# A change to a kernel

A Trainium2 kernel in Tile. Each change is traced through the code before it is run; then its result is given, and at the end why.

## The inputs

From the reference program:

~~~python
D_MODEL = 1024
BATCH = 1
SEQ = 512
DEPTH = 1
CHUNK = 64
EPS = 1e-6
POOL_WINDOWS = (2, 4, 8, 16)
POOL_WIDTH = D_MODEL
POOL_GROUP = POOL_WIDTH // len(POOL_WINDOWS)
LRU_WIDTH = D_MODEL
LRU_BLOCKS = 16
LRU_BLOCK = LRU_WIDTH // LRU_BLOCKS
CONV_WIDTH = 4
LRU_C = 8.0
SB_HEADS = 8
SB_HEAD_DIM = 128
SB_WIDTH = SB_HEADS * SB_HEAD_DIM
Q_BLOCK = 128
N_BRANCH = 3
IN_COLS = POOL_WIDTH + LRU_WIDTH + 3 * SB_WIDTH + N_BRANCH * D_MODEL
D_FF = ((8 * D_MODEL + 3 * 256 - 1) // (3 * 256)) * 256
DEPTH_2 = 2
HEAD_DIM = 64
MOBA_HEADS = 8
MOBA_BLOCK = 256
MOBA_TOPK = 3
MOBA_QCHUNK = 16
DIFF_HEADS = 4
DIFF_HEAD_DIM = 64
DIL_HEADS = 8
DIL_CONFIGS = ((128, 1), (512, 4), (2048, 16))
DIL_BLOCK = 128
MLA_HEADS = 4
MLA_Q_RANK = 256
MLA_KV_RANK = 128
MLA_NOPE_DIM = 128
MLA_ROPE_DIM = 64
MLA_V_DIM = 128
ROPE_THETA = 10000.0
REL_BUCKETS = 32
REL_MAX_DIST = 1024
N_BIAS_HEADS = MOBA_HEADS + DIFF_HEADS + DIL_HEADS
D_FF_2 = 2816
CONV_WIDTH_2 = 3
NEG = -1e30
def setup_inputs(seed=0):
    out = dict(first_inputs(seed))
    for name, value in second_inputs(seed + 1).items():
        if name != "x":
            out[name + "_2"] = value
    return out
def setup_inputs(seed=0):
    import zlib
    import numpy as np
    out = dict(_drawn_inputs(seed))
    spreads = {}
    factors = {'norm_mix': 3.035,
     'b_gate': 8.0,
     'b_rg': 8.0,
     'b_ig': 8.0,
     'q_norm': 8.0,
     'k_norm': 8.0,
     'norm_ffn': 3.776,
     'even_norm1_2': 4.173,
     'diff_subln_2': 5.131,
     'odd_norm1_2': 8.0,
     'mla_q_norm_2': 8.0,
     'mla_kv_norm_2': 8.0,
     'ffn_norm_2': 3.43,
     'ffn_conv_b_2': 4.972}
    for name, (base, spread) in spreads.items():
        noise = np.random.default_rng([zlib.crc32(name.encode()), seed]).standard_normal(out[name].shape)
        drawn = base * np.exp(spread * noise) if base else spread * noise
        out[name] = __import__('jax').numpy.asarray(drawn.astype(out[name].dtype))
    for name, factor in factors.items():
        out[name] = (out[name] * factor).astype(out[name].dtype)
    return out
~~~

## The kernel

This version passes the check below. Parts that the changes do not touch are left out, as marked.

~~~python
from contextlib import ExitStack
import numpy as np
import concourse.bass as bass
import concourse.tile as tile
from concourse import mybir
F32 = mybir.dt.float32
F32R = mybir.dt.float32r
BF16 = mybir.dt.bfloat16
AF = mybir.ActivationFunctionType
OP = mybir.AluOpType
PSUM = bass.MemoryType.PSUM
S = 512
# ... lines 13 to 16 left out
RL = 640
DMA_MAX = 2048
PARAMS = [
    ("norm_mix", 8), ("b_gate", 24), ("pool_scale", 8), ("conv_w", 32), ("conv_b", 8), ("b_rg", 8),
# ... lines 21 to 40 left out
class Unit:
    def __init__(self, key, xs, evac, mode="cm", share=None, c0=0):
        self.key, self.xs, self.evac, self.mode = key, xs, evac, mode
        self.share, self.c0 = share, c0
        self.w = None
        self.ps = None
# ... lines 47 to 51 left out
def col(w, k0, nk, c0, nc):
    return (w, k0, nk, c0, nc)
class Program:
    def __init__(self):
        self.steps = []
        self.keys = []
        self.begun = []
    def fn(self, f):
        self.steps.append(("fn", f))
    def load(self, u):
        if u.share is None:
            self.keys.append(u.key)
    def mm(self, u, ks):
        self.steps.append(("mm", u, list(ks)))
    def ev(self, u):
        self.steps.append(("ev", u))
    def dense(self, u, mid=()):
        self.load(u)
        self.mm(u, range(u.key[2]))
        for f in mid:
            self.fn(f)
        self.ev(u)
    def ready(self, u):
        if u.next == 0 and u not in self.begun:
            self.begun.append(u)
            self.load(u)
        self.steps.append(("ready", u))
    def rest(self, u):
        if u not in self.begun:
            self.load(u)
        self.steps.append(("rest", u))
        self.ev(u)
    def stagger(self, us, late=1):
        for u in us:
            self.load(u)
            self.mm(u, range(u.key[2] - late))
        for u in us:
            self.mm(u, range(u.key[2] - late, u.key[2]))
            self.ev(u)
def groups_of(keys):
    out = []
    for i, key in enumerate(keys):
        n = key[2] * key[4]
        if out and out[-1][1] + n <= DMA_MAX:
            out[-1][0].append(i)
            out[-1][1] += n
        else:
            out.append([[i], n])
    return out
class K:
    def __init__(self, tc, ctx, ap):
        self.tc, self.nc, self.ap = tc, tc.nc, ap
        self.T = {}
        self.n = 0
        self.ctx = ctx
    def pools(self):
# ... lines 108 to 115 stand in the diff
        ctx.enter_context(tc.manual_schedule())
    def slot(self, dt=F32):
        self.n += 1
        return self.slot_p.tile([128, 512], dt, tag="slot", name=f"slot{self.n}")
    def tiny(self):
        self.n += 1
        return self.tiny_p.tile([128, 4], F32, tag="tiny", name=f"tiny{self.n}")
    def psum(self):
        self.n += 1
        return self.ps_p.tile([128, 512], F32, tag="ps", name=f"ps{self.n}")
    def par(self, name, i):
        o = POFF[name] + i
        return self.par_t[:, o:o + 1]
    def tables(self):
        self.nc.scalar.preload_act_table_set("natural_log_exp_and_others")
    def plan(self, keys):
        self.keys = keys
        self.groups = groups_of(keys)
        self.offs = []
        o = 0
        for _, n in self.groups:
            self.offs.append(o)
            o += 128 * n
        self.where = {}
        for g, (idx, _) in enumerate(self.groups):
            c = 0
            for i in idx:
                self.where[i] = (g, c)
                c += keys[i][2] * keys[i][4]
        self.next_dma = 0
        self.next_split = 0
# ... lines 147 to 152 stand in the diff
            n = self.groups[g][1]
            t = self.raw_p.tile([128, DMA_MAX], F32, tag="raw", name=f"raw{g}")
            src = self.ap["w"][self.offs[g]:self.offs[g] + 128 * n].rearrange("(p n) -> p n", p=128)
            self.nc.sync.dma_start(out=t[:, :n], in_=src)
            self.raw[g] = t
# ... lines 158 to 164 stand in the diff
            n = self.keys[i][2] * self.keys[i][4]
            w = self.raw[g][:, c:c + n]
# ... lines 167 to 181 stand in the diff
        return (h[:, :nk * n].rearrange("p (k n) -> p k n", k=nk),
                lo[:, :nk * n].rearrange("p (k n) -> p k n", k=nk))
    def emit(self, prog):
        for st in prog.steps:
            if st[0] == "fn":
                st[1]()
            elif st[0] == "mm":
                self.emit_mm(st[1], st[2])
            elif st[0] == "ready":
                u, have = st[1], st[1].xs()
                k = u.next
                while k < u.key[2] and u.key[1] + k in have:
                    k += 1
                if k > u.next or u.w is None:
                    self.emit_mm(u, range(u.next, k))
                u.next = k
            elif st[0] == "rest":
                self.emit_mm(st[1], range(st[1].next, st[1].key[2]))
# ... lines 200 to 205 stand in the diff
            if u.share is None:
                u.w = u.piece = self.take(u.key)
            else:
                u.w = u.share.piece
        wh, wl = u.w
        nk = u.key[2]
        xs = u.xs()
        if u.mode == "cm":
            if u.ps is None:
                u.ps = self.psum()
            for k in ks:
                xh, xl = xs[u.key[1] + k]
                for a, b, f in ((wh, xh, 0), (wh, xl, 1), (wl, xh, 2)):
                    nc.tensor.matmul(u.ps, a[:, k, u.c0:u.c0 + 128], b, start=(k == 0 and f == 0),
                                     stop=(k == nk - 1 and f == 2))
        else:
            first, last, hold = u.mode
            if first:
                hold.extend(self.psum() for _ in range(4))
            u.ps = hold
            for k in ks:
                xh, xl = xs[u.key[1] + k]
                for t in range(4):
                    tt = slice(128 * t, 128 * t + 128)
                    for a, b, f in ((xh, wh, 0), (xh, wl, 1), (xl, wh, 2)):
                        nc.tensor.matmul(hold[t], a[:, tt], b[:, k, :],
                                         start=(first and k == 0 and f == 0),
                                         stop=(last and k == nk - 1 and f == 2))
    def hl_flipped(self, src):
        nc = self.nc
        h, lo = self.slot(F32R), self.slot(F32R)
        nc.scalar.copy(tiled(h), flipped(src))
        nc.vector.tensor_tensor(tiled(lo), flipped(src), tiled(h.bitcast(F32)), op=OP.subtract)
        return h, lo
    def hl(self, src, scale=None):
        nc = self.nc
        h, lo = self.slot(F32R), self.slot(F32R)
        if scale is None:
            nc.scalar.copy(h, src)
            nc.vector.tensor_tensor(lo, src, h.bitcast(F32), op=OP.subtract)
        else:
            nc.scalar.activation(h, src, AF.Copy, scale=scale)
            nc.vector.scalar_tensor_tensor(lo, src, scale, h.bitcast(F32), op0=OP.mult, op1=OP.subtract)
        return h, lo
# ... lines 250 to 252 left out
    def norm_tile(self, x, g):
        nc = self.nc
        self.T["xg"].append(self.hl(x, g))
        sq = self.slot()
        nc.scalar.activation(sq, x, AF.Square)
        if self.T["acc"] is None:
# ... lines 259 to 262 left out
    def rsqrt(self, ps, out, n):
        self.nc.scalar.activation(out, ps, AF.Ln, scale=-1.0 / n, bias=self.eps[:out.shape[0]])
        self.nc.scalar.activation(out, out, AF.Exp, scale=-0.5)
        return out
    def norm_end(self, tok=False, n=1024, acc="acc", rs="rs"):
        nc = self.nc
        ps = self.psum()
        nc.tensor.matmul(ps, self.nones, self.T[acc], start=True, stop=True)
        self.T[rs] = self.rsqrt(ps, self.slot(), n)
        if tok:
            self.norm_tok(n, acc, rs)
        self.T[acc] = None
# ... lines 275 to 280 left out
    def norm_tok(self, n, acc, rs):
        nc = self.nc
        pt = self.psum()
# ... lines 284 to 290 left out
    def mul_rs(self, ps, rs="rs", c=None):
        o = self.slot()
        if c is None:
            self.nc.vector.tensor_tensor(o, ps, self.T[rs], op=OP.mult)
        else:
            self.nc.vector.scalar_tensor_tensor(o, ps, c, self.T[rs], op0=OP.mult, op1=OP.mult)
        return o
    def setup(self):
        nc, ap = self.nc, self.ap
        self.T["x"] = []
        for k in range(8):
            x = self.slot()
            nc.sync.dma_start(out=x, in_=ap["x"][128 * k:128 * k + 128, :])
            self.T["x"].append(x)
            if k == 0:
                self.par_t = self.const.tile([128, NPAR], F32, name="par_t")
                nc.scalar.dma_start(out=self.par_t, in_=ap["par"])
# ... lines 308 to 310 left out
        ct = self.const.tile([128, 640], F32, name="ct")
# ... lines 312 to 314 left out
        self.invpos = self.const.tile([128, 64], F32, name="invpos")
        nc.scalar.dma_start(out=self.invpos, in_=ap["con"][:, COFF["invpos"]:COFF["invpos"] + 64])
        self.eps = self.const.tile([128, 1], F32, name="eps")
        nc.vector.memset(self.eps, EPS)
        self.ident_b = self.const.tile([128, 128], BF16, name="ident_b")
        self.mask_b = self.const.tile([128, 128], BF16, name="mask_b")
        nc.gpsimd.tensor_copy(self.ident_b, self.ident)
        nc.gpsimd.tensor_copy(self.mask_b, msk)
    def small_params(self):
        nc = self.nc
        self.small = self.const.tile([128, 12], F32, name="small")
# ... lines 326 to 330 left out
        nc.scalar.activation(t, t, AF.Ln, bias=1.0)
# ... lines 332 to 334 left out
        nc.vector.tensor_scalar(sm[:, 8:9], self.par("q_norm", 0), 128.0 ** -0.5, None, op0=OP.mult)
        self.gates_w = {}
        for nm in ("w_rg", "w_ig"):
            ts = []
            for half in range(2):
                g = self.slot()
                nc.gpsimd.memset(g, 0.0)
                gv = g.rearrange("p (k c) -> p k c", k=4)
                src = self.ap[nm].rearrange("(k b) i j -> b i k j", b=2)
                for b in range(2):
                    nc.scalar.dma_start(out=gv[64 * b:64 * b + 64, :, 64 * b:64 * b + 64],
                                        in_=src[b, :, 4 * half:4 * half + 4, :])
                ts.append(gv)
            self.gates_w[nm] = ts
    def lru_conv(self, k):
        def f(ps):
            nc = self.nc
            u = self.mul_rs(ps)
            xc = self.slot()
            cw = lambda j: self.par("conv_w", 8 * j + k)
            nc.scalar.activation(xc, u, AF.Identity, scale=cw(3), bias=self.par("conv_b", k))
# ... lines 356 to 361 left out
    def lru_gates(self, k):
        nc = self.nc
        xc = self.T.pop(("xc", k))
        pr, pi = self.psum(), self.psum()
        nc.tensor.matmul(pr, self.gates_w["w_rg"][k // 4][:, k % 4, :], xc, start=True, stop=True)
        nc.tensor.matmul(pi, self.gates_w["w_ig"][k // 4][:, k % 4, :], xc, start=True, stop=True)
        t, i = self.slot(), self.slot()
        nc.scalar.activation(t, pr, AF.Sigmoid, bias=self.par("b_rg", k))
        nc.scalar.activation(i, pi, AF.Sigmoid, bias=self.par("b_ig", k))
        nc.scalar.activation(t, t, AF.Tanh, scale=self.small[:, k:k + 1])
        nc.gpsimd.tensor_tensor(i, i, xc, op=OP.mult)
        self.T["lru", k] = (t, i)
    def lru_q(self, k):
        nc = self.nc
        t, i = self.T["lru", k]
        q = self.slot()
        nc.vector.tensor_scalar(q, t, 1.0, None, op0=OP.add)
        nc.vector.reciprocal(q, q)
        nc.gpsimd.tensor_tensor(i, i, q, op=OP.mult)
        self.T["lru", k] = (t, i, q)
    def lru_sqrt(self, k):
        t = self.T["lru", k][0]
        self.nc.scalar.activation(t, t, AF.Sqrt)
    def lru_scan(self, k):
        nc = self.nc
        t, i, q = self.T.pop(("lru", k))
        nc.vector.scalar_tensor_tensor(i, t, 2.0, i, op0=OP.mult, op1=OP.mult)
        nc.vector.tensor_scalar(q, q, 2.0, -1.0, op0=OP.mult, op1=OP.add)
        h = self.slot()
        nc.vector.tensor_tensor_scan(h, q, i, 0.0, op0=OP.mult, op1=OP.add)
        self.T.setdefault("yl", {})[k] = self.hl(h)
    def pool_evac(self, k):
        def f(ps):
            nc = self.nc
            u = self.mul_rs(ps)
            w = 2 ** (k // 2 + 1)
            s, d = u, 1
            while d < w:
                n = self.slot()
                nc.vector.tensor_copy(n[:, :d], s[:, :d])
                nc.vector.tensor_tensor(n[:, d:], s[:, d:], s[:, :S - d], op=OP.add)
                s, d = n, 2 * d
            p = self.slot()
            nc.vector.scalar_tensor_tensor(p[:, w:], s[:, w:], 1.0 / w, u[:, w:],
                                           op0=OP.mult, op1=OP.subtract)
            g = k // 2
            nc.vector.tensor_tensor(p[:, :w], s[:, :w], self.invpos[:, 16 * g:16 * g + w], op=OP.mult)
            nc.vector.tensor_tensor(p[:, :w], p[:, :w], u[:, :w], op=OP.subtract)
            self.T.setdefault("pp", {})[k] = self.hl(p)
        return f
    def pool_mix_unit(self, g, j, first=None):
        def ev(ps):
# ... lines 414 to 424 stand in the diff
            nc = self.nc
            g = self.T.pop(("gate", br, d))
            nc.vector.tensor_tensor(g, ps, g, op=OP.mult)
            if ("m", d) in self.T:
                nc.gpsimd.tensor_tensor(g, g, self.T["m", d], op=OP.add)
            self.T["m", d] = g
            if then:
                then(d)
        return Unit(col(("w_branch", br), 0, 8, 128 * d, 128), lambda: self.T[y], ev)
    def tok_units(self, w, c0, name, xs, rs="rs", nk=8, step=2):
        hold = []
        us = []
        def ev(last):
            def f(ps):
                if not last:
                    return
                vs = []
                for t in range(4):
                    v = self.slot()
                    self.nc.scalar.activation(v, hold[t], AF.Copy, scale=self.T[rs + "t"][:, 2 * t:2 * t + 1])
                    vs.append(v)
                self.T[name] = vs
                hold.clear()
            return f
        for k in range(0, nk, step):
            last = k + step >= nk
            us.append(Unit(col(w, k, step, c0, 512), xs, ev(last), mode=(k == 0, last, hold)))
        return us
    def sb_unit(self, which, h):
        c0 = 2048 + (1024 if which == "k" else 0) + 128 * h
        def ev(ps):
            q = self.mul_rs(ps)
            sq = self.slot()
            self.nc.scalar.activation(sq, q, AF.Square)
            self.T[which, h] = (q, sq)
        return Unit(col("w_in", 0, 8, c0, 128), self.xg, ev)
    def sb_norm(self, which, h):
        nc = self.nc
        q, sq = self.T[which, h]
        ps = self.psum()
        nc.tensor.matmul(ps, self.nones, sq, start=True, stop=True)
        self.rsqrt(ps, sq, 128)
        g = self.small[:, 8:9] if which == "q" else self.par("k_norm", 0)
        nc.vector.scalar_tensor_tensor(q, q, g, sq, op0=OP.mult, op1=OP.mult)
        self.T[which, h] = q
    PART = {0: (0, 0), 1: (1, 0), 2: (2, 0), 3: (1, 384)}
    PARTN = (512, 512, 256)
    def sb_scores(self, h):
        nc = self.nc
        q, k = self.T.pop(("q", h)), self.T.pop(("k", h))
        z = [self.psum() for _ in range(3)]
# ... lines 476 to 483 left out
        for b in (2, 0, 1):
            n = self.PARTN[b]
            t = self.slot()
            nc.scalar.activation(t[:, :n], z[b][:, :n], AF.Abs)
            nc.scalar.activation(t[:, :n], t[:, :n], AF.Exp, scale=-1.0)
            nc.scalar.activation(t[:, :n], t[:, :n], AF.Ln, bias=1.0)
            nc.vector.scalar_tensor_tensor(t[:, :n], z[b][:, :n], 0.0, t[:, :n], op0=OP.max, op1=OP.add)
            sp.append(t)
        self.T["sb", h] = (z, [sp[1], sp[2], sp[0]])
    def sb_sums(self, h):
# ... lines 494 to 504 left out
        for b in (2, 1, 0):
            n = self.PARTN[b]
            t = self.slot()
            nc.scalar.activation(t[:, :n], z[b][:, :n], AF.Exp)
            w.append(t)
        self.T["sb", h] = [w[2], w[1], w[0]]
    def sb_out(self, h):
        nc = self.nc
        w = self.T.pop(("sb", h))
        ps = self.psum()
# ... lines 515 to 521 left out
    def bias_tile(self, src):
        b = self.slot()
        t, off = src
        self.nc.sync.dma_start(out=b, in_=bass.AP(tensor=t.tensor, offset=t.offset + off,
                                                  ap=[[1, 128], [1, 512]]))
        return b
    def scores(self, maps):
        nc = self.nc
        out = []
        ss = [[self.psum() for _ in range(3)] for _ in maps]
# ... lines 532 to 540 left out
        for (_, bias), s in zip(maps, ss):
            p = [self.slot() for _ in range(3)]
            mx, sm = self.tiny(), self.tiny()
            out.append((p, mx, sm))
        for i in (3, 2, 0, 1):
            b, c = self.QPART[i]
            n = 128 * (i + 1)
            for (_, bias), s, (p, mx, sm) in zip(maps, ss, out):
                nc.vector.tensor_tensor_reduce(p[b][:, c:c + n], s[b][:, c:c + n], bias[:, 512 - n:], 1.0,
# ... lines 550 to 552 left out
        for p, mx, sm in out:
            for i in (3, 2, 0, 1):
                b, c = self.QPART[i]
                n = 128 * (i + 1)
                nc.scalar.activation(p[b][:, c:c + n], p[b][:, c:c + n], AF.Exp, bias=mx[:, i:i + 1],
                                     accum_out=sm[:, i:i + 1])
        return [(p, sm) for p, mx, sm in out]
    def normalise(self, p, sm, mix=None):
        nc = self.nc
        nc.vector.reciprocal(sm, sm)
        if mix is not None:
            nc.vector.tensor_scalar(sm, sm, self.nlam, None, op0=OP.mult)
        for i in (3, 2, 0, 1):
            b, c = self.QPART[i]
            n = 128 * (i + 1)
            if mix is None:
                nc.vector.tensor_scalar(p[b][:, c:c + n], p[b][:, c:c + n], sm[:, i:i + 1], None, op0=OP.mult)
            else:
                nc.vector.scalar_tensor_tensor(mix[b][:, c:c + n], p[b][:, c:c + n], sm[:, i:i + 1],
                                               mix[b][:, c:c + n], op0=OP.mult, op1=OP.add)
    def transposed(self, p):
        nc = self.nc
        out = [None] * 3
        for b in (0, 1, 2):
            ps = self.psum()
# ... lines 578 to 586 left out
            t = self.slot()
            if b == 1:
                nc.vector.tensor_copy(t[:, :n], ps[:, :n])
            else:
                nc.scalar.copy(t[:, :n], ps[:, :n])
            out[b] = t
        return out
    def value_unit(self, w, c0, name):
        def ev(ps):
            self.T[name] = self.mul_rs(ps)
        return Unit(col(w, 0, 8, c0, 128), self.xg, ev)
    def value_tokens(self, name):
        nc = self.nc
        v = self.T[name]
        ps = self.psum()
        for t in range(4):
            nc.tensor.transpose(ps[:, 128 * t:128 * t + 128], v[:, 128 * t:128 * t + 128], self.ident)
        o = self.slot()
        nc.scalar.copy(o, ps)
        self.T[name] = [o[:, 128 * t:128 * t + 128] for t in range(4)]
    def weighted(self, outs):
        for j in range(4):
            b, c = self.PART[j]
            n = S - 128 * j
            for pt, v, ps in outs:
                self.nc.tensor.matmul(ps[:, 128 * j:], v[j], pt[b][:, c:c + n], start=(j == 0), stop=(j == 3))
    def pair64(self, qn, kn, vn, bias_of, out, a):
        T = self.T
        def sc():
            q, k = T.pop((qn, a)), T.pop((kn, a))
            T[out, "p", a] = self.scores([([(q[r:r + 64], k[r:r + 64])], self.bias_tile(bias_of(2 * a + r // 64)))
                                          for r in (0, 64)])
        def no():
            for p, sm in T[out, "p", a]:
                self.normalise(p, sm)
        def tr():
            T[out, "p", a] = [self.transposed(p) for p, _ in T[out, "p", a]]
        def pv():
            ps = self.psum()
            v = T.pop((vn, a))
            self.weighted([(pt, [x[:, r:r + 64] for x in v], ps[r:r + 64])
                           for r, pt in zip((0, 64), T.pop((out, "p", a)))])
            T.setdefault(out, {})[a] = self.hl_flipped(ps)
        return dict(s=sc, n=no, t=tr, v=pv, need=[(vn, a)])
    def attention(self, prog, items, units, tail):
        n = len(items)
        fin = None
        done = set()
# ... lines 635 to 640 stand in the diff
                    prog.dense(x[0])
# ... lines 642 to 651 stand in the diff
                prog.fn(lambda nm=nm: self.value_tokens(nm))
        for it in range(n + 1):
            us = list(units[it]) if it < len(units) else []
# ... lines 655 to 662 stand in the diff
            if prev:
                prog.fn(prev["t"])
# ... lines 665 to 677 stand in the diff
            prog.fn(fin)
    def out_units(self, w, ys, g, names):
        us = []
        for d in range(8):
            def ev(ps, d=d):
                x = self.T["x"][d]
                self.nc.vector.tensor_tensor(x, ps, x, op=OP.add)
                if d == 0:
                    self.norm_begin()
                self.norm_tile(x, self.par(*g(d)))
            us.append(Unit(col(w, 0, 8, 128 * d, 128), lambda: self.T[ys], ev))
        return us
    def ffn(self, prog, w_gate, w_up, g0, u0, gate_ev, w_down, last, mid=()):
        for c in range(3):
            k0 = 8 * c
            n = min(8, 22 - k0)
            for f in range(k0, k0 + n):
                def gev(ps, f=f):
                    gate_ev(f, ps)
                def uev(ps, f=f):
                    t = self.T.pop(("gate", f))
                    self.nc.vector.tensor_tensor(t, ps, t, op=OP.mult)
                    self.T.setdefault("act", {})[f] = self.hl(t)
                prog.dense(Unit(col(w_gate, 0, 8, g0 + 128 * f, 128), self.xg, gev), mid if f == 0 else [])
                prog.dense(Unit(col(w_up, 0, 8, u0 + 128 * f, 128), self.xg, uev))
            us = []
            for d in range(8):
                def dev(ps, d=d, c=c):
                    x = self.T["x"][d]
                    self.nc.vector.tensor_tensor(x, ps, x, op=OP.add)
                    if c == 2:
                        last(d)
                us.append(Unit(col(w_down, k0, n, 128 * d, 128), lambda: self.T["act"], dev))
            prog.stagger(us[:2])
            for u in us[2:]:
                prog.dense(u)
            def drop(k0=k0, n=n):
                for f in range(k0, k0 + n):
                    self.T["act"].pop(f)
            prog.fn(drop)
    def silu_gate(self, f, ps):
        nc = self.nc
        t = self.mul_rs(ps)
        nc.scalar.activation(t, t, AF.Silu)
        nc.gpsimd.tensor_tensor(t, t, self.T["rs"], op=OP.mult)
        self.T["gate", f] = t
    def gelu_gate(self, layer):
        def ev(f, ps):
            nc = self.nc
            g = self.mul_rs(ps)
            a = self.slot()
            cw = lambda j: self.par("ffn_conv_w_2", 66 * layer + 22 * j + f)
            nc.scalar.activation(a, g, AF.Identity, scale=cw(2), bias=self.par("ffn_conv_b_2", 22 * layer + f))
            for j in (1, 0):
                s = 2 - j
                nc.vector.scalar_tensor_tensor(a[:, s:], g[:, :S - s], cw(j), a[:, s:], op0=OP.mult, op1=OP.add)
            nc.scalar.activation(a, a, AF.Gelu)
            nc.gpsimd.tensor_tensor(a, a, self.T["rs"], op=OP.mult)
            self.T["gate", f] = a
        return ev
    def next_norm(self, name, off=0):
        def last(d):
            if d == 0:
                self.norm_begin()
            self.norm_tile(self.T["x"][d], self.par(name, off + d))
        return last
    def first(self, prog):
        T, nc = self.T, self.nc
        def begin():
            self.norm_begin()
            for k in range(8):
                self.norm_tile(T["x"][k], self.par("norm_mix", k))
            T["x"] = None
        def begin_rs():
# ... lines 752 to 762 stand in the diff
            mix.append(self.pool_mix_unit(g, 0))
            mix.append(self.pool_mix_unit(g, 1, mix[-1]))
        for k in range(8):
            prog.dense(pool[k])
            if k < 4:
# ... lines 768 to 784 stand in the diff
            at(1, lambda k=k: self.lru_sqrt(k))
            at(2 + k, lambda k=k: self.lru_scan(k))
            at(2 + k, lambda k=k: self.lru_gates(4 + k))
# ... lines 788 to 802 stand in the diff
        for half in range(2):
            for u in self.tok_units("w_in", 4096 + 512 * half, ("v", half), self.xg):
                prog.dense(u)
        def norms(which, h):
# ... lines 807 to 813 stand in the diff
        prog.fn(norms("q", 0))
        prog.dense(q[1])
        prog.fn(norms("k", 0))
        prog.dense(k[1])
        prog.fn(norms("q", 1))
        for h in range(8):
            prog.fn(lambda h=h: self.sb_scores(h))
            prog.dense(q[h + 2] if h < 6 else g2[2 * (h - 6)])
            if h < 7:
                prog.fn(norms("k", h + 1))
            prog.fn(lambda h=h: self.sb_sums(h))
            prog.dense(k[h + 2] if h < 6 else g2[2 * (h - 6) + 1])
            if h < 6:
                prog.fn(norms("q", h + 2))
            prog.fn(lambda h=h: self.sb_out(h))
        def reload():
            T.pop(("v", 0)), T.pop(("v", 1))
            T["x"] = []
            for kk in range(8):
                x = self.slot()
                nc.sync.dma_start(out=x, in_=self.ap["x"][128 * kk:128 * kk + 128, :])
                T["x"].append(x)
        def split_m(d):
# ... lines 837 to 843 stand in the diff
        prog.fn(lambda: T.pop("ys"))
        prog.fn(reload)
        us = self.out_units("w_out", "mg", lambda d: ("norm_ffn", d), None)
        prog.stagger(us[:2])
        for u in us[2:]:
            prog.dense(u)
# ... lines 850 to 875 stand in the diff
            nc.vector.tensor_reduce(e[:, m:m + 1], lp[:, 2 * m], mybir.AxisListType.X, OP.add)
        nc.scalar.activation(e[:, 0:2], e[:, 0:2], AF.Exp)
        nc.vector.tensor_tensor(e[:, 2:3], e[:, 1:2], e[:, 0:1], op=OP.subtract)
        nc.vector.tensor_scalar(e[:, 2:3], e[:, 2:3], -0.2, None, op0=OP.add)
        self.nlam = e[:, 2:3]
        nc.vector.tensor_scalar(e[:, 3:4], self.par("diff_subln_2", 0), 0.8, None, op0=OP.mult)
        self.subln = e[:, 3:4]
    def chan_unit(self, w, c0, name):
        def ev(ps):
            self.T[name] = self.mul_rs(ps)
        return Unit(col(w, 0, 8, c0, 128), self.xg, ev)
    def query_unit(self, w, c0, name, c):
        def ev(ps):
            o = self.slot()
            self.nc.vector.scalar_tensor_tensor(flipped(o), tiled(ps), c, tiled(self.T["rs"]),
                                                op0=OP.mult, op1=OP.mult)
            self.T[name] = o
        return Unit(col(w, 0, 8, c0, 128), self.xg, ev)
    def even(self, prog):
        T, nc = self.T, self.nc
        w = "even_w_in"
        groups = []
        for i in range(4):
            groups.append([self.query_unit(w, 128 * i, ("qa", i), 0.125),
                           self.chan_unit(w, 512 + 128 * i, ("ka", i)),
                           (self.value_unit(w, 1024 + 128 * i, ("va", i)), ("va", i))])
        for i in range(4):
            groups.append([self.query_unit(w, 1536 + 128 * i, ("qd", i), 0.125),
                           self.chan_unit(w, 2048 + 128 * i, ("kd", i)),
                           (self.value_unit(w, 2560 + 128 * i, ("vd", i)), ("vd", i))])
        prog.dense(groups[0][0], [self.norm_rs])
        prog.dense(groups[0][1])
        prog.dense(groups[0][2][0])
        prog.dense(groups[1][0])
        prog.fn(lambda: self.value_tokens(("va", 0)))
        prog.dense(groups[1][1])
        flat = [u for g in groups for u in g][5:]
        units = [flat[0:3], flat[3:6], flat[6:9], flat[9:12], flat[12:15], flat[15:17], flat[17:19]]
        items = [self.pair64("qa", "ka", "va", lambda h: (self.R[0], RL * h), "o", a) for a in range(4)]
        def diff(h):
            def s():
                b = self.bias_tile((self.R[0], RL * (8 + h)))
                q, k = T.pop(("qd", h)), T.pop(("kd", h))
                T["dp", h] = self.scores([([(q[r:r + 64], k[r:r + 64])], b) for r in (0, 64)])
            def n():
                (p0, s0), (p1, s1) = T["dp", h]
                self.normalise(p0, s0)
                self.normalise(p1, s1, mix=p0)
                T["dp", h] = p0
            def t():
                T["dp", h] = self.transposed(T["dp", h])
            def v():
                ps = self.psum()
                self.weighted([(T.pop(("dp", h)), T.pop(("vd", h)), ps)])
                o, sq = self.slot(), self.slot()
                nc.vector.tensor_copy(tiled(o), flipped(ps))
                nc.scalar.activation(sq, o, AF.Square)
                T["do"] = (o, sq)
            def f():
                o, sq = T.pop("do")
                ps = self.psum()
                nc.tensor.matmul(ps, self.nones, sq, start=True, stop=True)
                self.rsqrt(ps, sq, 128)
                nc.vector.scalar_tensor_tensor(o, o, self.subln, sq, op0=OP.mult, op1=OP.mult)
                T["o"][4 + h] = self.hl(o)
            return dict(s=s, n=n, t=t, v=v, f=f)
        items += [diff(h) for h in range(4)]
        self.finish_mixer(prog, "even_w_out", 0, items, units)
# ... lines 944 to 950 stand in the diff
        prog.fn(lambda: T.pop("o"))
    def odd(self, prog):
        T, nc = self.T, self.nc
        sc = 192.0 ** -0.5
        w = "odd_w_in"
        def low_unit(c0, name, i, g):
            def ev(ps):
                c = self.mul_rs(ps)
                T.setdefault(name, []).append(self.hl(c, self.par(g, i)))
                sq = self.slot()
                nc.scalar.activation(sq, c, AF.Square)
                if i:
                    nc.gpsimd.tensor_tensor(sq, sq, T[name + "acc"], op=OP.add)
                T[name + "acc"] = sq
            return Unit(col(w, 0, 8, c0, 128), self.xg, ev)
        def rope(x):
            ps = self.psum()
            nc.tensor.matmul(ps, self.perm, x, start=True, stop=True)
            r = self.slot()
            nc.vector.tensor_tensor(r, ps, T["sin"], op=OP.mult)
            nc.gpsimd.tensor_tensor(x, x, T["cos"], op=OP.mult)
            nc.gpsimd.tensor_tensor(x, x, r, op=OP.add)
            return x
        def kr_ev(ps):
            T["kr"] = self.mul_rs(ps)
            for nm in ("cos", "sin"):
                T[nm] = self.slot()
                nc.sync.dma_start(out=T[nm], in_=self.ap["con"][:, COFF[nm]:COFF[nm] + 512])
            T["causal"] = self.slot()
            nc.sync.dma_start(out=T["causal"], in_=self.ap["con"][:, COFF["causal"]:COFF["causal"] + 512])
        g = []
        for i in range(4):
            g.append([self.query_unit(w, 128 * i, ("qc", i), 0.125),
                      self.chan_unit(w, 512 + 128 * i, ("kc", i)),
                      (self.value_unit(w, 1024 + 128 * i, ("vc", i)), ("vc", i))])
        def uq(b, first):
            def ev(ps):
                T["uq", b] = self.mul_rs(ps, "rsq", sc)
            return Unit(col("uq", 0, 2, 384 * UQ[b][0], 384), lambda: T["cq"], ev, share=first, c0=128 * UQ[b][1])
        def uk(h, first):
            def ev(ps):
                T["uk", h] = self.mul_rs(ps, "rskv")
            return Unit(col("ukv", 0, 1, 0, 512), lambda: T["ckv"], ev, share=first, c0=128 * h)
# ... lines 994 to 1017 left out
        prog.fn(lambda: [T.pop(x) for x in ("cq", "ckv", "cos", "sin")])
        def mla(a):
            def s():
                T["mp", a] = self.scores([([(T.pop(("uq", 2 * a + e)), T.pop(("uk", 2 * a + e))),
# ... lines 1022 to 1028 left out
            def v():
                for e, pt in enumerate(T.pop(("mp", a))):
                    h = 2 * a + e
                    ps = self.psum()
# ... lines 1033 to 1035 left out
        items = [mla(a) for a in range(2)]
        items += [self.pair64("qc", "kc", "vc", lambda h: (self.R[1], RL * h), "o", a) for a in range(4)]
        flat = [u for x in g for u in x][1:]
        units = [flat[0:2], flat[2:4], flat[4:6], flat[6:8], flat[8:10], flat[10:11]]
        self.finish_mixer(prog, "odd_w_out", 1, items, units)
        prog.fn(lambda: [T.pop(x) for x in ("vm", "causal", "kr", ("uq", 4), ("uq", 5))])
    def second(self, prog):
        T, nc = self.T, self.nc
# ... lines 1044 to 1047 left out
        def fin(d):
            x = T["x"][d]
            sq = self.slot()
# ... lines 1051 to 1056 left out
        def end():
            self.norm_end()
            for d in range(8):
                x = T["x"][d]
                nc.vector.scalar_tensor_tensor(x, x, self.par("final_norm_2", d), T["rs"],
# ... lines 1062 to 1064 left out
def build(tc, ap):
    with ExitStack() as ctx:
        k = K(tc, ctx, ap)
        prog = Program()
# ... lines 1069 to 1071 left out
        k.plan(prog.keys)
        k.emit(prog)
def all_keys():
    k = K.__new__(K)
    k.T, k.n, k.nc, k.ap = {}, 0, None, None
    prog = Program()
    k.first(prog)
    k.second(prog)
    return prog.keys
# ... lines 1081 to 1101 left out
def stream(a):
    w = weights(a)
    keys = all_keys()
    out = []
    for idx, _ in groups_of(keys):
        parts = []
        for i in idx:
            name, k0, nk, c0, nc = keys[i]
            m = w[name][128 * k0:128 * (k0 + nk), c0:c0 + nc].reshape(nk, 128, nc)
            parts.append(m.transpose(1, 0, 2).reshape(128, nk * nc))
        out.append(np.concatenate(parts, axis=1).reshape(-1))
# ... lines 1113 to 1118 left out
def constants():
# ... lines 1120 to 1139 left out
    oh = np.zeros((2, 33, RL), np.float32)
    b = bucket(d)
    for a in range(2):
        oh[a, b, np.arange(RL)] = d >= 0
    oh[0, 32] = np.where(d >= 0, 0.0, NEG)
    mult = (d <= 128).astype(int) + (d % 4 == 0) + (d % 16 == 0)
    mult = np.where(d >= 0, mult, 0)
    oh[1, 32] = np.where(mult > 0, np.log(np.maximum(mult, 1)), NEG)
    return c, oh
def arrays_of(inputs):
    a = {n: np.asarray(v) for n, v in inputs.items()}
    par = np.concatenate([a[n].reshape(c, 128) for n, c in PARAMS]).T
    con, oh = constants()
    return {
        "w": stream(a), "x": np.ascontiguousarray(a["x"][0].T), "par": np.ascontiguousarray(par),
        "con": con, "oh": oh, "w_rg": np.ascontiguousarray(a["w_rg"][0]),
        "w_ig": np.ascontiguousarray(a["w_ig"][0]), "rel_bias": a["rel_bias_2"],
        "diff_lambda": np.ascontiguousarray(a["diff_lambda_2"][0]),
    }
def kernel(**inputs):
# ... lines 1160 to 1163 left out
    for name, v in arrays_of(inputs).items():
# ... lines 1165 to 1171 left out
~~~

## The check

Each version is built for the chip and then run in the instruction-level simulator with its race detector on. The run must end, and the outputs must be finite and agree with the reference within bounds. A version can fail by a data race, a semaphore race, a deadlock, NaN or inf, wrong values, a read of memory that it has not written, or a refusal by the build. The simulator fills memory that was never written with NaN and refuses most reads of bytes that still belong to an earlier tile. Tile gives a tile its slot at its first write; tiles of one tag take their slots in the order in which the code first writes them, while other ready work may be reordered; a deadlock over slots is found when the kernel is built. The race detector takes semaphore waits and drains, with what follows from them, as order. Queue order serves between TensorE's matmuls and transposes, except in the row-tile case below; on another engine it does not order a compute instruction's write after an earlier compute instruction's read, whatever the distance. It also counts as data races, when nothing orders them, two engines on one PSUM bank and 32-partition quadrant, reads included; two matmuls from different row tiles of one tiling mode into one bank and quadrant; and two Pool instructions in which different Q7 cores both read or both write the same 16 partitions, the cores being counted from each operand's start partition. A wait on an engine's compute instruction covers its earlier compute instructions. Most reads of SBUF or PSUM bytes last written under another tensor's name are refused, padding included.

## Change 1, to the kernel above

~~~diff
--- before.py
+++ after.py
@@ -108,8 +108,8 @@
         tc, ctx = self.tc, self.ctx
         self.const = ctx.enter_context(tc.tile_pool(name="const", bufs=1))
         self.raw_p = ctx.enter_context(tc.tile_pool(name="raw", bufs=3))
-        self.wh_p = ctx.enter_context(tc.tile_pool(name="wh", bufs=5))
-        self.slot_p = ctx.enter_context(tc.tile_pool(name="slot", bufs=66))
+        self.wh_p = ctx.enter_context(tc.tile_pool(name="wh", bufs=6))
+        self.slot_p = ctx.enter_context(tc.tile_pool(name="slot", bufs=65))
         self.tiny_p = ctx.enter_context(tc.tile_pool(name="tiny", bufs=16))
         self.dram_p = ctx.enter_context(tc.tile_pool(name="scr", bufs=1, space=bass.MemoryType.DRAM))
         self.ps_p = ctx.enter_context(tc.tile_pool(name="ps", bufs=8, space=PSUM))
@@ -147,6 +147,8 @@
         self.next_piece = 0
         self.raw = {}
         self.split = {}
+        self.low = []
+        self.open = 0
     def issue_dma(self, upto):
         while self.next_dma < min(upto + 1, len(self.groups)):
             g = self.next_dma
@@ -158,7 +160,8 @@
             self.next_dma += 1
     def issue_split(self, upto):
         nc = self.nc
-        while self.next_split < min(upto + 1, len(self.keys)):
+        upto = min(upto, len(self.keys) - 1)
+        while self.next_split <= upto:
             i = self.next_split
             g, c = self.where[i]
             self.issue_dma(g)
@@ -167,15 +170,19 @@
             h = self.wh_p.tile([128, 1024], F32R, tag="wh", name=f"wh{i}")
             lo = self.wh_p.tile([128, 1024], F32R, tag="wl", name=f"wl{i}")
             nc.scalar.copy(h[:, :n], w)
-            nc.vector.tensor_tensor(lo[:, :n], w, h[:, :n].bitcast(F32), op=OP.subtract)
             self.split[i] = (h, lo)
+            self.low.append((lo[:, :n], w, h[:, :n].bitcast(F32), g if self.groups[g][0][-1] == i else None))
             self.next_split += 1
-            if self.groups[g][0][-1] == i:
+        while len(self.low) > (1 if upto < len(self.keys) - 1 else 0):
+            lo, w, h, g = self.low.pop(0)
+            nc.vector.tensor_tensor(lo, w, h, op=OP.subtract)
+            if g is not None:
                 self.issue_dma(g + 3)
     def take(self, key):
         i = self.next_piece
         assert self.keys[i] == key, (self.keys[i], key)
-        self.issue_split(i + 3)
+        self.issue_split(i + min(4, 5 - self.open))
+        self.open += 1
         self.next_piece += 1
         h, lo = self.split.pop(i)
         nk, n = key[2], key[4]
@@ -200,6 +207,7 @@
             else:
                 st[1].evac(st[1].ps)
                 st[1].ps = st[1].w = None
+                self.open -= st[1].share is None
     def emit_mm(self, u, ks):
         nc = self.nc
         if u.w is None:
@@ -414,11 +422,14 @@
             self.T.setdefault("yp", {})[2 * g + j] = self.hl(ps, self.par("pool_scale", 2 * g + j))
         return Unit(col(("w_pool", g), 0, 2, 0, 256),
                     lambda: [self.T["pp"][2 * g], self.T["pp"][2 * g + 1]], ev, share=first, c0=128 * j)
-    def gate_unit(self, br, d):
+    def gate_sigmoid(self, br, d):
+        t = self.T["gate", br, d]
+        self.nc.scalar.activation(t, t, AF.Sigmoid, bias=self.par("b_gate", 8 * br + d))
+    def gate_unit(self, br, d, later=False):
         def ev(ps):
-            t = self.mul_rs(ps)
-            self.nc.scalar.activation(t, t, AF.Sigmoid, bias=self.par("b_gate", 8 * br + d))
-            self.T["gate", br, d] = t
+            self.T["gate", br, d] = self.mul_rs(ps)
+            if not later:
+                self.gate_sigmoid(br, d)
         return Unit(col("w_in", 0, 8, 5120 + 1024 * br + 128 * d, 128), self.xg, ev)
     def branch_unit(self, br, d, y, then=None):
         def ev(ps):
@@ -635,6 +646,7 @@
         def unit(us):
             if us:
                 x = us.pop(0)
+                flush()
                 if isinstance(x, Unit):
                     prog.dense(x)
                 elif isinstance(x, tuple):
@@ -642,10 +654,13 @@
                     pend.append(x[1])
                 else:
                     prog.fn(x)
+            elif fresh:
+                prog.ready(fresh.pop(0))
             else:
                 for u in tail:
                     prog.ready(u)
         pend = []
+        fresh = list(tail)
         def flush():
             while pend:
                 nm = pend.pop(0)
@@ -655,8 +670,8 @@
             prev = items[it - 1] if it else None
             if it < n:
                 prog.fn(items[it]["s"])
+            flush()
             unit(us)
-            flush()
             if fin:
                 prog.fn(fin)
                 fin = None
@@ -665,13 +680,11 @@
             unit(us)
             if it < n:
                 prog.fn(items[it]["n"])
-            flush()
             if prev:
                 prog.fn(prev["v"])
                 fin = prev.get("f")
             while us:
                 unit(us)
-        flush()
         for u in tail:
             prog.ready(u)
         if fin:
@@ -752,11 +765,14 @@
             self.tables()
             self.norm_end(tok=True)
             self.small_params()
+            self.rel_load()
         prog.fn(self.setup)
         prog.fn(begin)
         for k in range(8):
             prog.dense(Unit(col("w_in", 0, 8, 1024 + 128 * k, 128), self.xg, self.lru_conv(k)),
                        [begin_rs] if k == 0 else [])
+            if k == 3:
+                prog.fn(self.rel)
         pool = [Unit(col("w_in", 0, 8, 128 * k, 128), self.xg, self.pool_evac(k)) for k in range(8)]
         mix = []
         for g in range(4):
@@ -768,17 +784,15 @@
                 prog.fn(lambda k=k: self.lru_gates(k))
             if 1 <= k < 5:
                 prog.fn(lambda k=k: self.lru_q(k - 1))
-            if k >= 3 and k % 2:
-                g = (k - 3) // 2
+            if k >= 4 and k % 2 == 0:
+                g = (k - 4) // 2
                 prog.dense(mix[2 * g])
                 prog.dense(mix[2 * g + 1])
-        merge0 = []
+        merge0 = [self.gate_unit(0, 0), mix[4], mix[5], self.gate_unit(0, 1), mix[6], mix[7], self.gate_unit(0, 2)]
         for d in range(8):
-            merge0.append(self.gate_unit(0, d))
             merge0.append(self.branch_unit(0, d, "yp"))
-        prog.dense(merge0[0])
-        prog.dense(mix[6])
-        prog.dense(mix[7])
+            if d < 5:
+                merge0.append(self.gate_unit(0, d + 3))
         fns = {}
         at = lambda i, f: fns.setdefault(i, []).append(f)
         for k in range(4):
@@ -788,15 +802,13 @@
             at(5 + k, lambda k=k: self.lru_q(4 + k))
             at(10, lambda k=k: self.lru_sqrt(4 + k))
             at(11 + k, lambda k=k: self.lru_scan(4 + k))
-        at(0, lambda: T.pop("pp"))
-        for i, u in enumerate(merge0[1:]):
+        at(6, lambda: T.pop("pp"))
+        for i, u in enumerate(merge0):
             prog.dense(u)
             for f in fns.get(i, []):
                 prog.fn(f)
         prog.fn(lambda: (T.pop("yp"), self.gates_w.clear()))
         for d in range(8):
-            if d == 1:
-                prog.fn(self.rel)
             prog.dense(self.gate_unit(1, d))
             prog.dense(self.branch_unit(1, d, "yl"))
         prog.fn(lambda: T.pop("yl"))
@@ -807,7 +819,7 @@
             return lambda: self.sb_norm(which, h)
         q = [self.sb_unit("q", h) for h in range(8)]
         k = [self.sb_unit("k", h) for h in range(8)]
-        g2 = [self.gate_unit(2, d) for d in range(8)]
+        g2 = [self.gate_unit(2, d, later=(d < 4)) for d in range(8)]
         prog.fn(self.tables)
         prog.dense(q[0])
         prog.dense(k[0])
@@ -837,7 +849,7 @@
             T.setdefault("mg", {})[d] = self.hl(T.pop(("m", d)))
         b2 = [self.branch_unit(2, d, "ys", split_m) for d in range(8)]
         for d in range(4, 8):
-            prog.dense(g2[d])
+            prog.dense(g2[d], [lambda d=d: self.gate_sigmoid(2, d - 4)])
         prog.fn(lambda: T.pop("xg"))
         for d in range(8):
             prog.dense(b2[d])
@@ -850,26 +862,34 @@
         prog.fn(lambda: T.pop("mg"))
         self.ffn(prog, "w_ffn_gate", "w_ffn_up", 0, 0, self.silu_gate, "w_ffn_down",
                  self.next_norm("even_norm1_2"), [self.norm_rs])
+    def rel_load(self):
+        nc = self.nc
+        self.rb = self.const.tile([33, 20], F32, name="rb")
+        nc.sync.dma_start(out=self.rb[0:32], in_=self.ap["rel_bias"])
+        nc.vector.memset(self.rb[32:33], 1.0)
+        self.oh = {}
+        for a in range(2):
+            for c0 in (0, 320):
+                self.oh[a, c0] = self.slot()
+                nc.sync.dma_start(out=self.oh[a, c0][:33, :320], in_=self.ap["oh"][a, :, c0:c0 + 320])
+        self.lp = self.slot()[:, :256].rearrange("p (a d) -> p a d", a=4)
+        src = self.ap["diff_lambda"]
+        nc.sync.dma_start(out=self.lp, in_=bass.AP(tensor=src.tensor, offset=src.offset,
+                                                   ap=[[0, 128], [64, 4], [1, 64]]))
     def rel(self):
         nc = self.nc
-        rb = self.const.tile([33, 20], F32, name="rb")
-        nc.sync.dma_start(out=rb[0:32], in_=self.ap["rel_bias"])
-        nc.vector.memset(rb[32:33], 1.0)
         self.R = []
         for a, (h0, h1) in enumerate(((0, 12), (12, 20))):
             n = h1 - h0
             r = self.dram_p.tile([n, RL], F32, name=f"relr{a}")
             for c0 in (0, 320):
-                oh, t, ps = self.slot(), self.slot(), self.psum()
-                nc.sync.dma_start(out=oh[:33, :320], in_=self.ap["oh"][a, :, c0:c0 + 320])
-                nc.tensor.matmul(ps[:n, :320], rb[:, h0:h1], oh[:33, :320], start=True, stop=True)
-                nc.vector.tensor_copy(t[:n, :320], ps[:n, :320])
+                t, ps = self.slot(), self.psum()
+                nc.tensor.matmul(ps[:n, :320], self.rb[:, h0:h1], self.oh.pop((a, c0))[:33, :320],
+                                 start=True, stop=True)
+                nc.scalar.copy(t[:n, :320], ps[:n, :320])
                 nc.sync.dma_start(out=r[:, c0:c0 + 320], in_=t[:n, :320])
             self.R.append(r)
-        lp = self.slot()[:, :256].rearrange("p (a d) -> p a d", a=4)
-        src = self.ap["diff_lambda"]
-        nc.sync.dma_start(out=lp, in_=bass.AP(tensor=src.tensor, offset=src.offset,
-                                                ap=[[0, 128], [64, 4], [1, 64]]))
+        lp = self.lp
         e = self.const.tile([128, 4], F32, name="lam")
         for m in range(2):
             nc.vector.tensor_tensor(lp[:, 2 * m], lp[:, 2 * m], lp[:, 2 * m + 1], op=OP.mult)
@@ -944,7 +964,7 @@
     def finish_mixer(self, prog, w, layer, items, units):
         T = self.T
         us = self.out_units(w, "o", lambda d: ("ffn_norm_2", 8 * layer + d), None)
-        self.attention(prog, items, units, us[:2])
+        self.attention(prog, items, units, us[:4])
         prog.fn(lambda: T.pop("xg"))
         for u in us:
             prog.rest(u)
~~~

### Trace

1. Hunks, in the diff's order.
 - Pools: `wh`/`wl` go from 5 to 6 buffers, `slot` from 66 to 65.
 - `plan`: adds `low` and `open`.
 - `issue_split`: the `wl` subtraction is queued, and one stays pending.
 - `take`: lookahead becomes `min(4, 5 - self.open)`.
 - `emit`: `open` falls at `ev` for unshared units.
 - `gate_unit`: the sigmoid may come later, in place.
 - `attention`: `flush` moves, `fresh` starts tail units one by one, and the tail is four units.
 - `first`: `rel` moves to after conv 3; mixes and gates are reordered.
 - `rel` is split into `rel_load` and `rel`; its PSUM copy moves to ScalarE.

2. SBUF bytes per partition. Raw is 3·8192 = 24576. `wh`+`wl` is 6·2·4096 = 49152. Slots are 65·2048 = 133120. Together that is 206848, or about 6,000 short of the limit (the Trainium skill's SBUF page gives about 208 KiB usable). The `tiny` tag adds 16·16 = 256 bytes unpadded. Const: `ct` is 2560, `invpos` 256, `ident_b` and `mask_b` 512, and `small`, `rb`, `lam` and `eps` about 150. `par_t` is NPAR·4; the full list is left out, but counting the names used gives roughly 334 columns, about 1340 bytes. These figures come to about 211.9 thousand, near 1 KiB inside. Padding of the small tiles costs some hundreds more. It appears to fit narrowly; the exact sum cannot be formed from the printed lines.

3. Can six `wh` buffers be overrun? At `take(i)` with `open` = o, splits run to i+min(4, 5-o). Live pieces are i-o..i+5-o at most, which is six.
 - First trip: o=0, keys 0..4, five pieces.
 - Stagger: o=1 at i+1 goes to i+5, span i..i+5, six.
 - Tail of four from i0: limits are i0+4, i0+5, i0+5, i0+5, again six.
 - A shared first unit lowers `open` while its second unit still reads the piece. In the printed mixes the second follows at once, and at o=0 the limit of 4 leaves a spare buffer. The order of `uq`/`uk` is left out.

4. Can a matmul read a `wl` whose subtraction is still pending? The pending entry is always the newest split. `take(i)` reaches i+1 or more whenever `open` is at most 4, and the last key drains `low` to 0. Four is the tail's maximum, and later units are taken only in `rest`, after earlier evacuations. At i0+4 the first four have ended, so o=0. Piece i is therefore always written before its use.

5. Does the delayed read hold raw buffers too long? `issue_dma(g + 3)` follows the emitted subtraction for g's last key, as `low.append` carries g. Every printed key is at most 1024 columns, so a full group holds at least two keys. The first call covers keys 0..4, groups 0..2: three raw tiles. Later a pending key in group g plus at most four new keys reaches g+2, already issued after g-1 finished. No DMA awaits a reader written behind it.

6. Does the four-unit tail exhaust eight PSUM banks? `scores` writes six, so with three held banks before a later `s` its sixth would wait until one of its first is evacuated.
 - Even: n=8, unit lists of 3,3,3,3,3,2,2. In trips 0..6 both `unit(us)` calls get real units. Trip 7 runs `s` first, then fresh0 and fresh1; trip 8 has no `s` and takes fresh2 and fresh3.
 - Odd: n=6, lists 2,2,2,2,2,1. Trip 5 runs `s`, vc3, then fresh0; trip 6 has no `s` and starts fresh1 and fresh2. The final `ready` loop starts the fourth.
 
 Nothing opens before the last `s`. Afterwards four held banks leave four for transposes, `v` and `f`, each evacuated as written. The bank cycle does not form.

7. Are value tokens ready once the last `flush` is gone? Even: v7 is the second unit of trip 6, flushed in trip 7 right after `s`, and read by `v` in trip 8. Odd: vc3 is the first unit of trip 5; the empty `us` path does not flush, but trip 6 calls `flush()` unconditionally before `prev["v"]`. vc2 comes in trip 3 and is flushed in trip 4; trip 5 reads it.

8. Do key order and taking order agree for the tail? `ready` loads a unit on its first call, and `emit` takes it even with no k available, since `u.w is None`. Both follow the same step order, so the assertion in `take` holds. An empty matmul range only names a PSUM tile, and `start` still falls on k=0.

9. Merge order. `merge0` is gate0, mix4, mix5, gate1, mix6, mix7, gate2, then branch d and gate d+3: 7+8+5 = 20 units. Branch 0 at index 7 needs all of `yp`; mix7 is at index 5. `T.pop("pp")` at 6 follows the last mix. Gate d precedes branch d, e.g. gate 3 at 8, branch 3 at 13. The last scan is at 14, inside 20, before `yl` is read. Deferred sigmoids for d=0..3 run in the mids of g2[4..7], before `b2`.

10. Slots, 65. A tile is taken to leave after its last accessor.
 - End of pools: xg 16, rs 1, gate weights 4, yp 8, pp 8, lru 12, xc 4 = 53, plus about five temporaries.
 - Index 10: xg and rs 17, yp 16, yl 8, lru 12, gates and m 5 = 58; the scan at 11 adds about three.
 - `rel_load` adds five early, with x dying and few xc alive.
 - Stick-breaking stays near 60. An odd estimate is 61 to 63, with some lines left out.
 
 No count exceeds 65, though the margin is thin.

11. `rel` bytes and engines. `rb[0:32]` comes by DMA and row 32 by memset, under the same tile. Each `oh` writes `[:33,:320]` and the matmul reads just that. `lp` is fully loaded over 256 columns. `rel_load` runs in conv 0's mid; `rel` after conv 3. ScalarE may read fp32 PSUM and write SBUF, as the Trainium skill's PSUM page allows. R in DRAM is finished far before `bias_tile` reads it. Accesses stay tracked on tiles, so removed waits are regenerated by Tile.

12. Weighing. No certain fault was found. The riskiest new access is the matmul on a delayed `wl`; `self.issue_split(i + min(4, 5 - self.open))` closes it, since it always reaches beyond i. Remaining doubts are the near-full SBUF and the slot peak with one slot fewer in partly omitted odd code. The forecast is a pass.

Verdict before the run: it passes the check (chance of passing: 80 in 100).

### Result

The version passed the check.

## Why change 1 passed

A near version deadlocked:

~~~text
DeadlockException: Deadlock detected!
Tile wh198_8326 (needed by I-8328, InstTensorCopy from kernel.py::171) is waiting for a slot of tag 'wh' of pool 'wh' (bufs=6); all of that tag's slots are held by wh192_7916, wh193_7975, wh194_8070, wh195_8131, wh196_8233, wh197_8283.
Tile raw102_8482 (needed by I-8483, InstDMACopy from kernel.py::157) is waiting for a slot of tag 'raw' of pool 'raw' (bufs=3); all of that tag's slots are held by raw100_8237, raw101_8330, raw99_8074.
If the tiles on a line above must be live at the same time, raise bufs= for their tag or give some of them another tag.
  line 1185, in kernel: with tile.TileContext(nc) as tc:
~~~

From that version to this one:

~~~diff
--- before.py
+++ after.py
@@ -149,4 +149,5 @@
         self.split = {}
         self.low = []
+        self.open = 0
     def issue_dma(self, upto):
         while self.next_dma < min(upto + 1, len(self.groups)):
@@ -181,5 +182,6 @@
         i = self.next_piece
         assert self.keys[i] == key, (self.keys[i], key)
-        self.issue_split(i + 4)
+        self.issue_split(i + min(4, 5 - self.open))
+        self.open += 1
         self.next_piece += 1
         h, lo = self.split.pop(i)
@@ -206,4 +208,5 @@
                 st[1].evac(st[1].ps)
                 st[1].ps = st[1].w = None
+                self.open -= st[1].share is None
     def emit_mm(self, u, ks):
         nc = self.nc
~~~

The riskiest place is split lookahead while output units stay open. In the even mixer a `ready` unit holds its `wh`/`wl` pair until `rest` emits its last matmuls. The rule, from Tile and the message: a tile waits for a free slot of its tag, and `wh` has six.

With o units open, `self.issue_split(i + min(4, 5 - self.open))` leaves at most pieces i-o to i+5-o live: six. The tail's four takes from i0 stop at i0+4, i0+5, i0+5, i0+5. `self.open -= st[1].share is None` gives the room back at evacuation.

The near version used `i + 4`. Counting keys from the code, the first layer loads 168 and the even mixer 24, so key 192 is its first output unit. Trip 7 of `attention` starts 192 and 193; trip 8 takes 194, which splits up to 198. That is 192 to 198, seven pieces. The message fits: `wh198` waits while `wh192` to `wh197` hold all six. `wh192` is freed only after its `rest`, which needs attention output emitted later, likely stuck behind the blocked ScalarE copy. The `raw102` wait is likely a consequence. Tile finds this while building, so nothing reaches a chip.

The trace in hindsight. Step 3 decided it: its limits i0+4, i0+5, i0+5, i0+5 and six live pieces recount correctly. Step 6 correctly places the tail starts that make the limit matter.

Step 12 names the delayed `wl` as the riskiest access and says the call "always reaches beyond i". At the last key no later key exists, so nothing beyond i is split; the `else 0` drain writes that piece, as step 4 says. The near run broke on `wh` slots instead.

Step 2's total and step 10's stick-breaking and odd peaks rest partly on estimates or left-out lines; step 3 leaves the `uq`/`uk` order unseen. The pass settles that SBUF fits, that 65 slots suffice, and that no bank or raw cycle forms in the build.

To carry over. When a change both deepens weight prefetch and lets more units stay open, count the open pieces plus the lookahead against the pool's buffers at each take, not only in the steady state.
